# A change to a kernel

A Trainium2 kernel in raw Bass. Each change is traced through the code before it is run; then its result is given, and at the end why.

## The inputs

From the reference program:

~~~python
D_MODEL = 1024
BATCH = 1
SEQ = 1024
DEPTH = 1
N_MIXERS = 2
MLSTM_HEADS = 4
MLSTM_DK = 128
MLSTM_DV = D_MODEL // MLSTM_HEADS
MLSTM_CHUNK = 128
QK_WIDTH = MLSTM_HEADS * MLSTM_DK
V_WIDTH = MLSTM_HEADS * MLSTM_DV
N_GATE_COLS = 4 * MLSTM_HEADS
MLSTM_IN_WIDTH = 2 * QK_WIDTH + 2 * V_WIDTH + N_GATE_COLS
FORGET_BIAS = 3.0
POOL_WINDOWS = (2, 4, 8, 16)
POOL_GROUPS = len(POOL_WINDOWS)
POOL_GROUP_WIDTH = D_MODEL // POOL_GROUPS
D_FF = 4 * D_MODEL
PLE_DIM = 256
N_MLSTM_LAYERS = (DEPTH + N_MIXERS - 1) // N_MIXERS
N_POOL_LAYERS = DEPTH // N_MIXERS
EPS = 1e-6
RWKV_HEADS = 8
RWKV_HEAD_DIM = 64
RWKV_WIDTH = RWKV_HEADS * RWKV_HEAD_DIM
DECAY_LORA = 64
ICLR_LORA = 64
GN_EPS = 64e-5
ATT_HEADS = 8
ATT_HEAD_DIM = 64
ATT_WIDTH = ATT_HEADS * ATT_HEAD_DIM
KV_LATENT = 128
IDX_HEADS = 8
IDX_HEAD_DIM = 64
TOPK_MAX = 256
Q_BLOCK = 128
NUM_BUCKETS = 32
MAX_DISTANCE = 128
NORM_EPS = 1e-6
N_SHIFT = 3 * RWKV_WIDTH + DECAY_LORA + ICLR_LORA
N_IN = sum(COL_SIZES)
def setup_inputs(seed=0):
    out = dict(first_inputs(seed))
    for name, value in second_inputs(seed + 1).items():
        if name != "x":
            out[name + "_2"] = value
    return out
def setup_inputs(seed=0):
    import zlib
    import numpy as np
    out = dict(_drawn_inputs(seed))
    spreads = {}
    factors = {'norm_ple': 8.0,
     'ple_gate_b': 8.0,
     'ada_b_2': 5.023,
     'norm_g_2': 4.541,
     'w2_2': 5.173,
     'a0_2': 2.76,
     'k_k_2': 74.681,
     'k_a_2': 3.061,
     'lnx_g_2': 58.431,
     'lnx_b_2': 200.0,
     'kv_norm_g_2': 8.0,
     'w_uk_2': 4.048,
     'rel_bias_2': 23.42}
    for name, (base, spread) in spreads.items():
        noise = np.random.default_rng([zlib.crc32(name.encode()), seed]).standard_normal(out[name].shape)
        drawn = base * np.exp(spread * noise) if base else spread * noise
        out[name] = __import__('jax').numpy.asarray(drawn.astype(out[name].dtype))
    for name, factor in factors.items():
        out[name] = (out[name] * factor).astype(out[name].dtype)
    return out
~~~

## The kernel

This version passes the check below. Parts that the changes do not touch are left out, as marked.

~~~python
import numpy as np
import concourse.bass as bass
from concourse import mybir
from concourse.alu_op_type import AluOpType as ALU
F32 = mybir.dt.float32
F32R = mybir.dt.float32r
ACT = mybir.ActivationFunctionType
AX = mybir.AxisListType.X
P = 128
T = 1024
D = 1024
HALF = 512
# ... lines 13 to 22 left out
RP = 4
RL = 64
LEVELS = 6
GN_EPS = 64e-5
# ... lines 27 to 34 left out
PARAMS = [("norm_mix", 8), ("norm_mlp", 8), ("norm_ple", 8), ("norm_final", 8), ("head_norm", 8),
          ("ple_gate_b", 8), ("c", 8), ("ada_b", 24), ("norm_g", 8), ("mu", 13), ("w0", 4), ("a0", 4),
          ("k_k", 4), ("k_a", 4), ("r_k", 4), ("lnx_g", 4), ("lnx_b", 4), ("kv_norm", 1),
# ... lines 38 to 42 left out
CONSTS = [("ident", 128), ("ones", 128), ("head_ones", 128), ("causal", 128), ("mask_fwd", 128),
          ("mask_bwd", 128), ("mask_ra", 128), ("levels", LEVELS * RL), ("level0t", RL),
          ("eye2", RL)]
# ... lines 46 to 55 left out
def constant_tile():
# ... lines 57 to 61 left out
    put("ident", (i == j).astype(np.float32))
    put("ones", np.ones((P, P), np.float32))
    put("head_ones", (i // RL == j // RL).astype(np.float32))
# ... lines 65 to 67 left out
    il, t = i % RL, np.arange(RL)[None, :]
# ... lines 69 to 110 left out
class Stream:
    def __init__(self, nc, m, name):
        S = new_semaphore(nc)
# ... lines 114 to 158 left out
    def half_products(self, pe, n, s, hf, tiles):
        m, nc = self.m, self.nc
        for k, (bank, xh, xl, first, final) in enumerate(tiles):
# ... lines 162 to 167 left out
    def multiply(self, pe, units, hi, lo):
        def unit(n, s):
# ... lines 170 to 174 left out
        with pe.Fori(0, units // 2) as i:
            for s in range(2):
                unit(i * 2 + s, s)
        if units % 2:
            unit(units - 1, 0)
    def drain(self, eng, hf, units, take, credit=2, per_unit=None):
# ... lines 181 to 220 left out
        S = new_semaphore(nc)
# ... lines 222 to 243 left out
    def half_product(self, pe, n, bank, hf, hi, lo, taken, before, ready=None):
# ... lines 245 to 258 left out
def load_scan_rows(sp, m, d, c, q):
    src = m.d["scan_rows"][q, scan_row(d, c):scan_row(d, c) + MH].rearrange("r t -> (r t)")
    sp.dma_start(m.tmp[:, 2 * q + d, :], src.partition_broadcast(P)).then_inc(m.rows_loaded[q][d], 16)
def mlstm_front(nc, m):
    S = new_semaphore(nc)
# ... lines 264 to 269 left out
    summed, variance, rooted, inverse = S("in_summed"), S("in_variance"), S("in_rooted"), S("in_inverse")
# ... lines 271 to 283 left out
    gates = m.tmp[0:16, 0:2, :]
    rows = [m.tmp[0:64, n, 0:256] for n in range(8)]
# ... lines 286 to 303 left out
    with nc.Block() as block:
# ... lines 305 to 361 left out
        def _(pe):
            def turn_values(n):
                pe.wait_ge(taken, 2 * n + 2)
                for hf in range(2):
                    if n > V1:
                        pe.wait_ge(v_copied, 2 * (n - V1) + hf - 1)
                    for c in range(4):
                        last = nc.tensor.transpose(m.ps[:, 6 + hf, c * P:(c + 1) * P],
                                                   m.chunk(VSLOT + n % 4, slice(hf * HALF + c * P, hf * HALF + (c + 1) * P)), m.const("ident"))
                    last.then_inc(v_turned, 1)
            def turn_keys(c):
# ... lines 373 to 376 left out
                for h in range(MH):
                    last = nc.tensor.transpose(m.ps[:, 6 + c % 2, h * P:(h + 1) * P],
                                               m.chunk(QK + MH + h, slice(c * L, (c + 1) * L)), m.const("ident"))
# ... lines 380 to 388 left out
            for n in range(2, FRONT):
                for hf in range(2):
                    j = 2 * n + hf
                    st.half_product(pe, n, bank(n, hf), hf, XF, XR, taken, j - BANKS + 1)
                    if n == 2:
# ... lines 394 to 396 left out
                        nc.tensor.matmul(m.ps[:, 6 + hf, :], m.const("ones"), even[:, half(hf)], start=True, stop=True
                                         ).then_inc(summed, 1)
# ... lines 399 to 406 left out
                if n == 11:
                    pe.wait_ge(v_copied, 16)
                    pe.wait_ge(exp_ready, 4)
                    for q, r in enumerate((g, w, em)):
                        nc.tensor.transpose(m.ps[:, 6, 64 * q:64 * q + 64], r, m.const("ident")[0:64, 0:64]
                                            ).then_inc(turned, 1)
        @block.scalar
        def _(act):
# ... lines 415 to 431 left out
            for hf in range(2):
                act.wait_ge(variance, hf + 1)
                nc.scalar.activation(m.rmix[:, half(hf)], m.rmix[:, half(hf)], ACT.Sqrt).then_inc(rooted, 1)
# ... lines 435 to 463 left out
        def _(pool):
# ... lines 465 to 475 left out
            for n in range(2, FRONT):
                if n + 2 < FRONT:
                    st.lo(pool, n + 2)
                if n == 4:
                    nc.gpsimd.memset(m.values[:, :, :, DV:DV + 1], 1.0).then_inc(zeroed, 1)
                    pool.wait_ge(summed, 2)
# ... lines 482 to 484 left out
        def _(dve):
# ... lines 486 to 503 left out
            for hf in range(2):
                dve.wait_ge(summed, hf + 1)
                nc.vector.tensor_scalar(m.rmix[:, half(hf)], m.ps[:, 6 + hf, :], 1.0 / D, EPS, ALU.mult, ALU.add).then_inc(variance, 1)
            for hf in range(2):
                dve.wait_ge(rooted, hf + 1)
                nc.vector.reciprocal(m.rmix[:, half(hf)], m.rmix[:, half(hf)]).then_inc(inverse, 1)
                dve.wait_ge(inverse, hf + 1)
# ... lines 511 to 517 left out
            for n in range(1, FRONT):
# ... lines 519 to 560 left out
                if n == 12:
                    dve.wait_ge(turned, 3)
                    nc.vector.tensor_copy(m.gcols[:], m.ps[:, 6, 0:192].rearrange("p (a b) -> p a b", a=3)
# ... lines 564 to 568 left out
def mlstm_scan(nc, m):
# ... lines 570 to 572 left out
    mxb = [m.tmp[:, d, :] for d in range(2)]
    qi = [m.tmp[:, 2 + d, :] for d in range(2)]
    arg = [m.tmp[:, 4 + d, :] for d in range(2)]
    prob = [m.tmp[:, 6 + d, :] for d in range(2)]
# ... lines 577 to 581 left out
    S = new_semaphore(nc)
# ... lines 583 to 602 left out
    with nc.Block() as block:
# ... lines 604 to 621 left out
        def _(pool):
            for u, (d, c, s) in enumerate(units):
# ... lines 624 to 626 left out
                mask = m.const("mask_bwd" if d else "mask_fwd").unsqueeze(1).to_broadcast([P, MH, L])
# ... lines 628 to 636 left out
        def _(act):
            def decays(u):
# ... lines 639 to 641 left out
                for h in range(MH):
                    a = arg[d][:, h * L:(h + 1) * L]
                    ins = nc.scalar.activation(a, a, ACT.Exp, bias=m.gcols[:, 0, r + h:r + h + 1], scale=-1.0)
# ... lines 645 to 651 left out
            for u, (d, c, s) in enumerate(units):
# ... lines 653 to 656 left out
                for h in range(MH):
                    r = scan_row(d, c) + h
                    ins = nc.scalar.mul(wv[d][:, h, :], m.values[:, c, h, :], m.gcols[:, 1, r:r + 1])
# ... lines 660 to 666 left out
        def _(pe):
# ... lines 668 to 683 left out
            for u, (d, c, s) in enumerate(units):
# ... lines 685 to 704 left out
        def _(dve):
# ... lines 706 to 713 left out
            def normalizers(u):
# ... lines 715 to 719 left out
                nc.vector.scalar_tensor_tensor(x, norm, 1.0, m.gcols[:, 2, r:r + MH], ALU.mult, ALU.max).then_inc(den_step, 1)
# ... lines 721 to 723 left out
                nc.vector.reciprocal(x, x).then_inc(den_ready, 1)
# ... lines 725 to 768 left out
def block_one_tail(nc, m):
    S = new_semaphore(nc)
# ... lines 771 to 781 left out
    summed, variance, rooted, inverse = S("norm_summed"), S("norm_variance"), S("norm_rooted"), S("norm_inverse")
# ... lines 783 to 797 left out
    R = [m.tmp[:, hf, :] for hf in range(2)]
    sq = [m.tmp[:, 2 + q, :] for q in range(2)]
    S1 = [m.tmp[:, 4 + hf, :] for hf in range(2)]
    S2 = [m.tmp[:, 6 + hf, :] for hf in range(2)]
# ... lines 802 to 805 left out
    ss = m.gcols[:, 0, 0:NC * MH]
    hot, relb, brow = m.xtra[0:32, 0:NDIST], m.xtra[0:32, NDIST:NDIST + AH], m.xtra[0:AH, HALF:HALF + NDIST]
    ckv_r = [m.tmp[:, 2 + hf, :] for hf in range(2)]
# ... lines 809 to 822 left out
    with nc.Block() as block:
        @block.sync
        def _(sp):
# ... lines 826 to 834 left out
            def after_attention_unit(i):
# ... lines 836 to 847 left out
                elif i == 10:
                    sp.wait_ge(bias_stored, 16)
                    sp.dma_start(m.d["bias_copies"], m.d["bias_rows"].unsqueeze(1).to_broadcast([AH, P, NDIST])
# ... lines 851 to 882 left out
        def _(pe):
# ... lines 884 to 889 left out
            def token_sums(bank, tile):
                return nc.tensor.matmul(m.ps[:, bank, :], m.const("ones"), tile, start=True, stop=True)
            def turn_heads(f):
                for hf in range(2):
# ... lines 894 to 897 left out
                    for c in range(4):
                        last = nc.tensor.transpose(m.ps[:, 4 + q % 4, c * P:(c + 1) * P],
                                                   m.chunk(HS + 4 * hf + c, slice(f * P, (f + 1) * P)), m.const("ident"))
# ... lines 901 to 921 left out
            for g in range(FF_GROUPS):
                for q in range(KT):
                    n = M0 + g * G + q
                    if g == 0 and q == 0:
                        st.half_product(pe, n, 0, 0, NH_T, NL_T, taken, 2 * n - 3, tiles_ready(n_lo, 0))
                        for hf in range(2):
                            pe.wait_ge(x_added, 2 * KT - 3 + hf)
                            token_sums(4 + hf, S1[hf]).then_inc(summed, 1)
# ... lines 930 to 932 left out
                for q in range(KT):
                    n = M0 + g * G + KT + q
                    full(n, HH_T, HL_T, (lambda hf, g=g: tiles_ready(hid_lo, hf, g * G)) if q == 0 else None)
                    if g == 2 and q == 0:
                        pe.wait_ge(ada_added, PIECES)
                        for c in range(3 * KT):
                            last = nc.tensor.matmul(m.ps[:, 6, c:c + 1], acc[:, c * P:(c + 1) * P], m.const("ones")[:, 0:1],
# ... lines 940 to 958 left out
            for i in range(2 * KT):
# ... lines 960 to 963 left out
                if i == 1:
                    for h in range(2):
                        pe.wait_ge(x2_added, 2 * KT - 3 + h)
                        token_sums(6 + h, S1[h]).then_inc(summed, 1)
# ... lines 968 to 974 left out
            def turn(bank, chunk, hf, done):
                for t in range(4):
                    last = nc.tensor.transpose(m.ps[:, bank, t * P:(t + 1) * P],
                                               m.chunk(chunk, slice(hf * HALF + t * P, hf * HALF + (t + 1) * P)), m.const("ident"))
# ... lines 979 to 990 left out
            def after_unit(i):
                hf, u = divmod(i, NA)
                if u == 2:
                    pe.wait_ge(ckv_squared, hf + 1)
                    nc.tensor.matmul(m.ps[:, 4, :], m.const("ones"), ckv_r[hf], start=True, stop=True).then_inc(ckv_summed, 1)
# ... lines 996 to 1021 left out
        def _(act):
            def square_and_round(j, before, squared, added, done, gain):
# ... lines 1024 to 1029 left out
                nc.scalar.activation(sq[hf] if k else S1[hf], x, ACT.Square).then_inc(squared, 1)
            def root(tile, ready, count, done):
                act.wait_ge(ready, count)
                nc.scalar.activation(tile, tile, ACT.Sqrt).then_inc(done, 1)
# ... lines 1034 to 1051 left out
            for n in range(W0):
# ... lines 1053 to 1056 left out
                if n == 2:
                    act.wait_ge(h_steps, 1)
                    nc.scalar.activation(ss, ss, ACT.Sqrt).then_inc(h_rooted, 1)
# ... lines 1060 to 1070 left out
            for hf in range(2):
                root(R[hf], variance, hf + 1, rooted)
# ... lines 1073 to 1109 left out
            for h in range(2):
                root(R[h], variance, 3 + h, rooted)
# ... lines 1112 to 1151 left out
        def _(pool):
            def add_square(j, before, squared, added):
                k, hf = divmod(j - before, 2)
                if k:
                    pool.wait_ge(squared, 2 * k + hf + 1)
# ... lines 1157 to 1212 left out
        def _(dve):
# ... lines 1214 to 1218 left out
            def token_factor(base, bank, added):
                for hf in range(2):
                    dve.wait_ge(summed, base + hf + 1)
                    nc.vector.tensor_scalar(R[hf], m.ps[:, bank + hf, :], 1.0 / D, EPS, ALU.mult, ALU.add).then_inc(variance, 1)
                for hf in range(2):
                    dve.wait_ge(rooted, base + hf + 1)
                    nc.vector.reciprocal(R[hf], R[hf]).then_inc(inverse, 1)
                dve.wait_ge(inverse, base + 2)
# ... lines 1227 to 1243 left out
            for n in range(W0):
# ... lines 1245 to 1252 left out
                if n == 2:
                    dve.wait_ge(h_rooted, 1)
                    nc.vector.reciprocal(ss, ss).then_inc(h_steps, 1)
                    dve.wait_ge(h_steps, 2)
                if n in (2, 3):
                    for c in range(4 * n - 8, 4 * n - 4):
                        hc = m.chunk(HS + c).rearrange("p (h v) -> p h v", h=MH)
                        nc.vector.tensor_tensor(hc, hc, ss[:, c * MH:(c + 1) * MH].unsqueeze(2).to_broadcast([P, MH, DV]),
# ... lines 1261 to 1352 left out
            def join_inverse(hf):
                for q, tile in enumerate((S2[hf], S1[hf])):
                    dve.wait_ge(j_rooted, 2 * hf + q + 1)
                    nc.vector.reciprocal(tile, tile).then_inc(j_inverse, 1)
# ... lines 1357 to 1368 left out
            def latent_steps(hf, u):
# ... lines 1370 to 1372 left out
                if u == 4:
                    dve.wait_ge(ckv_rooted, hf + 1)
                    nc.vector.reciprocal(ckv_r[hf], ckv_r[hf]).then_inc(ckv_inverse, 1)
# ... lines 1376 to 1445 left out
def index_scores(nc, m):
    S = new_semaphore(nc)
# ... lines 1448 to 1450 left out
    with nc.Block() as block:
# ... lines 1452 to 1477 left out
        def _(act):
            for i, (b, h) in enumerate(units):
# ... lines 1480 to 1488 left out
        def _(dve):
            for i, (b, h) in enumerate(units):
# ... lines 1491 to 1499 left out
                if h == AH - 1:
                    dve.wait_ge(relu_used, i + 1)
                    nc.vector.tensor_tensor(acc[:, n - P:n], acc[:, n - P:n], m.const("causal"), ALU.add).then_inc(masked, 1)
# ... lines 1503 to 1506 left out
HN_ORDER = [12] + [n for p in range(RP) for n in [4 + p, p, 8 + p] + OTHERS[5 * p:5 * p + 5]] + OTHERS[5 * RP:]
# ... lines 1508 to 1514 left out
def select_and_project(nc, m):
    S = new_semaphore(nc)
# ... lines 1517 to 1520 left out
    kk_raw, squared, summed, clamped, rooted = S("kk_raw"), S("kk_squared"), S("kk_summed"), S("kk_clamped"), S("kk_rooted")
    inverse, kk_ready, factor_ready, neg_ready = S("kk_inverse"), S("kk_ready"), S("key_factor"), S("rate_negated")
# ... lines 1523 to 1530 left out
    top8 = m.gcols[:, 0, 0:8]
    ROUNDS = TOPK // 8
    HALVES = 2 * HN_UNITS
    K, R, KK, A, W, C = [m.chunk(c) for c in (PK, PR_, PKK, PA, PW_, PC)]
# ... lines 1535 to 1537 left out
    LONG = 14 * RL
# ... lines 1539 to 1542 left out
    def mixed(unit):
        n = HN_ORDER.index(unit)
        return mixes.index(n) + 1, [R, K, V, LO][unit // 4]
    def key_mix(p):
        return 3 * p + 2
    with nc.Block() as block:
# ... lines 1549 to 1585 left out
        def _(pool):
# ... lines 1587 to 1591 left out
            for j in range(HALVES):
# ... lines 1593 to 1613 left out
                if p is not None:
                    pool.wait_ge(e2_ready, p + 1)
                    nc.gpsimd.tensor_tensor(R, R, X, ALU.mult).then_inc(r_ready, 1)
                    nc.gpsimd.tensor_copy(m.pl[:, p, :], X[:, RL - 1:T:RL]).then_inc(ends_ready, 1)
# ... lines 1618 to 1622 left out
        def _(pe):
# ... lines 1624 to 1632 left out
            def head_sums(done):
                for hf in range(2):
                    nc.tensor.matmul(m.ps[:, 4 + hf, :], m.const("head_ones"), X[:, half(hf)], start=True, stop=True
                                     ).then_inc(done, 1)
            for j in range(HALVES):
                st.half_product(pe, j // 2, j % 4, j % 2, NH, NL, taken, j - 3)
                p = group_at(j, 1)
                if p is not None:
                    lora(p, 1)
                    pe.wait_ge(squared, p + 1)
                    if p:
                        pe.wait_ge(bonus_out, 2 * p)
                    head_sums(summed)
# ... lines 1646 to 1654 left out
        def _(act):
            def drain_mixed(j):
                n, hf = divmod(j, 2)
                unit = HN_ORDER[n]
                q, dst = mixed(unit)
                if q == 1:
                    act.wait_ge(consts_ready, 3)
                else:
                    act.wait_ge(shifted, q - 1)
                    if unit % 4:
                        act.wait_ge([r_stored, rk_stored, bonus_stored][unit // 4], 16 * (unit % 4))
                nc.scalar.mul(dst[:, half(hf)], m.ps[:, j % 4, :], rest_mu[:, unit:unit + 1]).then_inc(mixed_raw, 1)
                nc.scalar.mul(S1[:, 1 + hf * HALF:1 + (hf + 1) * HALF], m.ps[:, j % 4, :], m.par("mu", unit)).then_inc(taken, 1)
            def drain_plain(j):
# ... lines 1669 to 1672 left out
                nc.scalar.activation(m.tmp[:, i % 2, :], m.ps[:, j % 4, :], HN_FUNCS[HN_ORDER[n]]).then_inc(taken, 1)
                act.wait_ge(taken, j + 1)
                act.dma_start(m.d["hn_out"][HN_ORDER[n], hf], m.tmp[:, i % 2, :]).then_inc(stored[i % 2], 16)
# ... lines 1676 to 1680 left out
            for j in range(HALVES):
# ... lines 1682 to 1693 left out
                if p is not None:
# ... lines 1695 to 1699 left out
                    nc.scalar.activation(X, KK, ACT.Square).then_inc(squared, 1)
# ... lines 1701 to 1706 left out
                if p is not None:
                    act.wait_ge(clamped, 2 * (p + 1))
                    nc.scalar.activation(X, X, ACT.Sqrt).then_inc(rooted, 1)
# ... lines 1710 to 1738 left out
        def _(dve):
            def clamp(p):
                for hf in range(2):
                    dve.wait_ge(summed, 2 * p + hf + 1)
                    nc.vector.tensor_scalar(X[:, half(hf)], m.ps[:, 4 + hf, :], 1e-24, None, ALU.max).then_inc(clamped, 1)
            def normalize_keys(p):
                dve.wait_ge(rooted, p + 1)
                for hf in range(2):
                    nc.vector.reciprocal(X[:, half(hf)], X[:, half(hf)]).then_inc(inverse, 1)
                dve.wait_ge(inverse, 2 * (p + 1))
# ... lines 1749 to 1765 left out
            nc.vector.memset(keep[:, 0:LONG:RL], 0.0).then_inc(keep_ready, 1)
# ... lines 1767 to 1788 left out
def sparse_attention(nc, m):
    S = new_semaphore(nc)
# ... lines 1791 to 1810 left out
    with nc.Block() as block:
        @block.sync
        def _(sp):
            for g, dst in enumerate((RK, RV, RB)):
# ... lines 1815 to 1825 left out
        def _(pe):
# ... lines 1827 to 1836 left out
            def turn(u):
# ... lines 1838 to 1843 left out
                for kb in range(b + 1):
                    last = nc.tensor.transpose(m.ps[:, 4 + kb // 4, (kb % 4) * P:(kb % 4 + 1) * P],
                                               s[u % 3][:, kb * P:(kb + 1) * P], m.const("ident"))
# ... lines 1847 to 1867 left out
            def turn_outputs(b):
                pe.wait_ge(o_scaled, b + 1)
                pe.wait_ge(olat_ready, min(AH * (b + 1) + 1, len(units)))
                for q in range(4):
                    last = nc.tensor.transpose(m.ps[:, 6, q * P:(q + 1) * P], otok[:, q * P:(q + 1) * P], m.const("ident"))
                last.then_inc(o_turned, 1)
            N = len(units)
            scores(0)
            for u in range(N + 3):
                if u + 1 < N:
                    scores(u + 1)
                if u < N:
# ... lines 1880 to 1882 left out
                if 1 <= u <= N:
                    values(u - 1)
                if 2 <= u < N + 2:
                    output(u - 2)
        @block.scalar
        def _(act):
# ... lines 1889 to 1904 left out
            for u, (b, h) in enumerate(units):
# ... lines 1906 to 1919 left out
        def _(pool):
            for b in range(NB):
# ... lines 1922 to 1928 left out
                nc.gpsimd.tensor_tensor(bsel[b % 2][:, :, 256 - w:], bwin[:, :, 256 - w:],
                                        sel[:, n - w:n].unsqueeze(1).to_broadcast([P, AH, w]), ALU.add).then_inc(biased, 1)
        @block.vector
        def _(dve):
# ... lines 1933 to 1935 left out
            nc.vector.tensor_scalar(sel0[:, P:2 * P], m.const("causal"), -1.0, DROP, ALU.is_lt, ALU.mult).then_inc(sel_ready, 1)
# ... lines 1937 to 1961 left out
            def scale(b):
                dve.wait_ge(exp_ready, AH * (b + 1))
                rec.done(nc.vector.reciprocal(recip, sums[b % 2]))
# ... lines 1965 to 1967 left out
                nc.vector.tensor_tensor(otok.rearrange("p (h d) -> p h d", h=AH),
                                        m.ps[:, 7, :].rearrange("p (h d) -> p h d", h=AH),
                                        recip.unsqueeze(2).to_broadcast([P, AH, 64]), ALU.mult).then_inc(o_scaled, 1)
# ... lines 1971 to 1982 left out
def rwkv_scan(nc, m):
    S = new_semaphore(nc)
# ... lines 1985 to 1997 left out
    both = t[:, 0:1024].rearrange("p (q x) -> p q x", q=2)
    inv, invt = both[:, 0, :], both[:, 1, :]
# ... lines 2000 to 2003 left out
    eye = m.const("eye2")
# ... lines 2005 to 2010 left out
    def cell(p):
        return slice(p * RL, p * RL + RL)
    def keys(c, p, hh):
        return m.chunk((RB, RK)[c % 2] + p, slice(c // 2 * P + 64 * hh, c // 2 * P + 64 * hh + 64))
    def values(c, p, hh, rows=slice(None)):
# ... lines 2016 to 2023 left out
    def chunk_cols(c):
        return slice(RL * c, RL * c + RL)
    groups = [(p, par) for p in range(RP) for par in range(2)]
    z_loaded, gb_loaded, attn_gated, attn_hi, attn_lo = S("attn_z_loaded"), S("gb_loaded"), S("attn_gated"), S("attn_hi"), S("attn_lo")
    with nc.Block() as block:
# ... lines 2029 to 2041 left out
        def _(pe):
            def chunk_products(i):
                for par in range(2):
# ... lines 2045 to 2047 left out
                    for p in range(RP):
                        for q, g in enumerate((RB, RK)):
# ... lines 2050 to 2054 left out
            def turn(i):
                A, B = banks(i)
                for par in range(2):
                    pe.wait_ge(mats_masked, 4 * i + par + 1)
                    for p in range(RP):
                        for q, g in enumerate((RB, RK)):
                            last = nc.tensor.matmul(m.ps[tile64(par ^ q), A + par, p * P:(p + 1) * P],
                                                    m.chunk(g + p, chunk_cols(2 * i + par)), m.const("ident"),
# ... lines 2063 to 2065 left out
                for g, at in ((RA, 0), (RV, 256)):
                    for p, par in groups:
                        for hh in range(2):
                            o = tile64(par ^ hh if g == RA else 1 - par)
                            last = nc.tensor.matmul(m.ps[o, B + hh, at + p * RL:at + (p + 1) * RL],
# ... lines 2071 to 2086 left out
            def level(i, l):
# ... lines 2088 to 2099 left out
                for hh in range(2):
# ... lines 2101 to 2104 left out
                    for p in range(RP):
                        for q in (1, 0) if l < LEVELS - 1 else (1,):
                            for par in range(2):
# ... lines 2108 to 2110 left out
                                last = nc.tensor.matmul(m.ps[tile64(par) if q == 0 else o, bank, at + p * RL:at + (p + 1) * RL],
# ... lines 2112 to 2191 left out
        def _(pool):
            nc.gpsimd.memset(st, 0.0).then_inc(zero_state, 1)
            lv = m.const("level0t").unsqueeze(1).to_broadcast([P, RP, RL])
            for i in range(NPAIR):
# ... lines 2196 to 2199 left out
                for n, (par, hh) in enumerate(((0, 0), (0, 1), (1, 0), (1, 1))):
# ... lines 2201 to 2207 left out
                nc.gpsimd.tensor_tensor(invt.rearrange("p (a b) -> p a b", b=RL), x0.rearrange("p (a b) -> p a b", b=RL),
                                        eye.unsqueeze(1).to_broadcast([P, 2 * RP, RL]), ALU.add).then_inc(invt_ready, 1)
# ... lines 2210 to 2257 left out
        def _(dve):
            def by_pair(ap):
                return ap.rearrange("p (a x) -> p a x", a=RP)
            def by_head(ap):
                return ap.rearrange("p (a b) -> p a b", b=RL)
            def mask_products(i):
                ra = m.const("mask_ra").unsqueeze(1).to_broadcast([P, RP, P])
                for n, (par, hh) in enumerate(((0, 0), (0, 1), (1, 0), (1, 1))):
# ... lines 2266 to 2268 left out
            def first_inverse(i):
                for h in range(2):
                    dve.wait_ge(y1, 2 * LEVELS * i + h + 1)
                    nc.vector.tensor_tensor(by_head(inv[:, 256 * h:256 * h + 256]), by_head(m.ps[:, rows_bank(i, h), 0:256]),
                                            eye.unsqueeze(1).to_broadcast([P, RP, RL]), ALU.add).then_inc(first_rows, 1)
            def mask_level(i, l):
                lv = m.const("levels")[:, l * RL:(l + 1) * RL].unsqueeze(1).to_broadcast([P, RP, RL])
# ... lines 2276 to 2278 left out
                                            ).then_inc(y1_masked, 1)
            def grow(i, l):
                q = 0 if l < LEVELS - 1 else 1
                for h in range(2):
                    dve.wait_ge(ty, 2 * (GROWS * i + l - 1) + h + 1)
                    x = both[:, q:2, 256 * h:256 * h + 256]
                    if h == 0:
                        y = m.ps[:, 3 - rows_bank(i, 0), 256 * q:512].rearrange("p (q x) -> p q x", q=2 - q)
                    else:
                        y = m.ps[:, 1:3, 0:256] if l < LEVELS - 1 else m.ps[:, 3 - rows_bank(i, 1):4 - rows_bank(i, 1), 0:256]
                    nc.vector.tensor_tensor(x, x, y, ALU.add).then_inc(t_grown, 1)
            def add_u(c):
                i, r = c // 2, tile64(c % 2)
                dve.wait_ge(uv_copied, 2 * i + 2)
                dve.wait_ge(u_ready, c + 1)
                nc.vector.tensor_tensor(all_values(c, r), m.ps[r, 4:6, 0:256].rearrange("r b (a x) -> r b a x", a=RP),
                                        heads(uv[:, i % 2, :])[r], ALU.add).then_inc(u_added, 1)
            def add_state_and_output(c):
                dve.wait_ge(s_ready, c + 1)
                nc.vector.tensor_tensor(st, st, by_pair(m.ps[:, 7, 0:256]), ALU.add).then_inc(s_added, 1)
                dve.wait_ge(s_added, c + 1)
                nc.vector.tensor_tensor(st, st, m.pl[:, :, c:c + 1].to_broadcast([P, RP, RL]), ALU.mult
                                        ).then_inc(s_scaled, 1)
                dve.wait_ge(y_ready, c + 1)
                dve.wait_ge(rs_copied, c + 1)
                y = m.chunk(RC, chunk_cols(c), n=RP)
                nc.vector.tensor_tensor(y, y, by_pair(m.ps[:, 6, 256:512]), ALU.add).then_inc(y_added, 1)
            dve.wait_ge(zero_state, 1)
            for i in range(NPAIR):
                mask_products(i)
                if i:
                    add_u(2 * i - 2)
                first_inverse(i)
                if i:
                    add_state_and_output(2 * i - 2)
                mask_level(i, 1)
                grow(i, 1)
                if i:
                    add_u(2 * i - 1)
                mask_level(i, 2)
                grow(i, 2)
                if i:
                    add_state_and_output(2 * i - 1)
                for l in range(3, LEVELS):
                    mask_level(i, l)
                    grow(i, l)
            for c in (2 * NPAIR - 2, 2 * NPAIR - 1):
                add_u(c)
                add_state_and_output(c)
F_GA, F_X, F_Z, F_BONUS, F_HI = 0, 8, 12, 8, 20
GB_AT = [24, 25, 26, 27, 32, 33, 34, 35]
MERGED_HI = [28, 29, 30, 31, 36, 37, 38, 39]
YB_LO, YB_HI = 28, 36
Z_AT = 32
PASS = KT // 2
FINISH_HALVES = [4] * (2 * PASS) + [1] * (2 * KT)
def load_projected(sp, m, n, chunk, loaded):
    sp.dma_start(m.chunk(chunk).rearrange("p (h t) -> p h t", h=2), m.d["hn_out"][n].rearrange("h p t -> p h t")
                 ).then_inc(loaded, 16)
def finish_weights(m, n):
    if n < 2 * PASS:
        return m.d["w_pab"][1 - n // PASS][n % PASS]
    return m.d["w_o"][(n - 2 * PASS) % KT]
def finish_outputs(nc, m, out):
    S = new_semaphore(nc)
    st = m.finish
    JA, JO = 4 * PASS, 8 * PASS
    N = 2 * RP
    unit = [divmod(n, 2) for n in range(N)]
    bonus_loaded, z_loaded, ga_loaded = [S(f"bonus_loaded{p}") for p in range(RP)], S("z_loaded"), [S(f"ga_loaded{k}") for k in range(KT)]
    x_loaded = [S(f"residual_loaded{k}") for k in range(KT)]
    meaned, centred, squared, summed, var, rooted = [S("gn_" + x) for x in ("mean", "centred", "squared", "summed", "var", "rooted")]
    inverse, normed, bonus_ready, gn_sum, gn_gated = S("gn_inverse"), S("gn_normed"), S("bonus_biased"), S("gn_bonus_added"), S("gn_gated")
    y_hi, y_lo = S("rwkv_hi"), S("rwkv_lo")
    taken, merged, m_hi, m_lo = S("finish_bank_taken"), S("merged"), S("merged_hi"), S("merged_lo")
# ... lines 2354 to 2360 stand in the diff
    def rwkv(p, hf):
        return m.chunk(RC + p, half(hf))
    def pair_product(pe, j, n, out_chunk, hf, hi, lo, ready=None):
        s, nn = n % SLOTS, out_chunk % 2
        pe.wait_ge(st.lo_ready, n + 1)
# ... lines 2366 to 2372 stand in the diff
            w = slice((nn * 4 + k) * P, (nn * 4 + k + 1) * P)
            o = m.ps[:, j % 8, :]
            nc.tensor.matmul(o, m.hi4[:, s, w], m.rounded(hi + k, half(hf)), start=(k == 0), stop=False)
            nc.tensor.matmul(o, m.hi4[:, s, w], m.rounded(lo + k, half(hf)), start=False, stop=False)
            last = nc.tensor.matmul(o, m.lo4[:, s, w], m.rounded(hi + k, half(hf)), start=False, stop=(k == 3))
        last.then_inc(st.products, 1)
    with nc.Block() as block:
        @block.sync
        def _(sp):
            for p in range(RP):
                for hf in range(2):
                    sp.dma_start(m.chunk(F_BONUS + p, half(hf)), m.d["bonus"][2 * p + hf]).then_inc(bonus_loaded[p], 16)
            st.load(sp, 2, finish_weights(m, 2))
            st.load(sp, 3, finish_weights(m, 3))
            for k in range(4):
                load_projected(sp, m, 13 + k, F_Z + k, z_loaded)
            sp.wait_ge(summed, N)
            for k in range(KT):
                load_projected(sp, m, 21 + k, F_GA + k, ga_loaded[k])
            for n in range(SLOTS, 2 * PASS):
                st.load(sp, n, finish_weights(m, n))
            sp.wait_ge(gn_gated, N)
            for k in range(KT):
                sp.dma_start(m.chunk(F_X + k), m.d["residual"][k]).then_inc(x_loaded[k], 16)
            for n in range(2 * PASS, st.units):
                st.load(sp, n, finish_weights(m, n))
            for hf in range(2):
                for k in range(KT):
                    sp.wait_ge(o_scaled, hf * KT + k + 1)
                    sp.dma_start(out[k][:, half(hf)], m.chunk(F_X + k, half(hf))).then_inc(o_stored, 16)
            sp.wait_ge(o_stored, 16 * 2 * KT)
        @block.tensor
        def _(pe):
            for n, (p, hf) in enumerate(unit):
# ... lines 2407 to 2413 stand in the diff
                    pair_product(pe, j, c // 2, c, hf, YB_HI, YB_LO)
            for c in range(KT):
                for hf in range(2):
                    j = JA + 2 * c + hf
                    pair_product(pe, j, PASS + c // 2, c, hf, F_HI, RC,
                                 (lambda k: pe.wait_ge(y_lo, 2 * k + hf + 1)) if c == 0 else None)
            def last_sums(hf):
                pe.wait_ge(o_added, (KT - 1) * (hf + 1))
                nc.tensor.matmul(m.ps[:, 4 + hf, :], m.const("ones"), S1[hf], start=True, stop=True).then_inc(o_summed, 1)
            for i in range(2 * KT):
                hf, u = divmod(i, KT)
                n, j = 2 * PASS + i, JO + i
                pe.wait_ge(st.lo_ready, n + 1)
                pe.wait_ge(taken, j - 3 if i >= 4 else j - 7)
                for k in range(KT):
                    if i == 0 or i == KT:
                        pe.wait_ge(m_lo, 2 * k + hf + 1)
                    w, o, s = slice(k * P, (k + 1) * P), m.ps[:, j % 4, :], n % SLOTS
                    hi, lo = MERGED_HI[k], GB_AT[k]
                    nc.tensor.matmul(o, m.hi4[:, s, w], m.rounded(hi, half(hf)), start=(k == 0), stop=False)
                    nc.tensor.matmul(o, m.hi4[:, s, w], m.rounded(lo, half(hf)), start=False, stop=False)
                    last = nc.tensor.matmul(o, m.lo4[:, s, w], m.rounded(hi, half(hf)), start=False, stop=(k == KT - 1))
                last.then_inc(st.products, 1)
                if i == KT + 1:
                    pe.wait_ge(taken, JO)
                    last_sums(0)
            last_sums(1)
        @block.scalar
        def _(act):
            def bonus_bias(p):
                act.wait_ge(bonus_loaded[p], 32)
                b = m.chunk(F_BONUS + p)
                nc.scalar.activation(b, b, ACT.Identity, bias=m.par("lnx_b", p)).then_inc(bonus_ready, 1)
            def rounded_rwkv(n):
                p, hf = unit[n]
                act.wait_ge(gn_gated, n + 1)
                nc.scalar.copy(m.rounded(F_HI + p, half(hf)), rwkv(p, hf)).then_inc(y_hi, 1)
            def rounded_merged(c):
                for hf in range(2):
                    act.wait_ge(merged, 2 * c + hf + 1)
                    nc.scalar.copy(m.rounded(MERGED_HI[c], half(hf)), m.chunk(GB_AT[c], half(hf))).then_inc(m_hi, 1)
            def square_out(i):
                hf, u = divmod(i, KT)
                act.wait_ge(taken, JO + i + 1)
                before = (KT - 1) * hf + max(u - 2, 0)
                if u and before:
                    act.wait_ge(o_added, before)
                nc.scalar.activation(osq[u % 2] if u else S1[hf], m.chunk(F_X + u, half(hf)), ACT.Square).then_inc(o_squared, 1)
            def last_root(hf):
                act.wait_ge(o_var, hf + 1)
                nc.scalar.activation(R[hf], R[hf], ACT.Sqrt).then_inc(o_rooted, 1)
            st.hi(act, 0)
            for n, (p, hf) in enumerate(unit):
# ... lines 2467 to 2475 stand in the diff
            st.hi(act, 3)
            for n in range(N):
                rounded_rwkv(n)
                if n % 2 and 4 + n // 2 < 6:
                    st.hi(act, 4 + n // 2)
            for c in range(KT):
                if c < 2:
                    st.hi(act, PASS + 2 + c)
                if c:
                    rounded_merged(c - 1)
                if c in (4, 5):
                    st.hi(act, 2 * PASS + c - 4)
            rounded_merged(KT - 1)
            st.hi(act, 2 * PASS + 2)
            st.hi(act, 2 * PASS + 3)
            for i in range(2 * KT):
                if i + 4 < 2 * KT:
                    st.hi(act, 2 * PASS + i + 4)
                square_out(i)
                if i == KT + 3:
                    last_root(0)
            last_root(1)
        @block.gpsimd
        def _(pool):
            def add_bonus(n):
                p, hf = unit[n]
                pool.wait_ge(normed, n + 1)
                pool.wait_ge(bonus_ready, p + 1)
                nc.gpsimd.tensor_tensor(rwkv(p, hf), rwkv(p, hf), m.chunk(F_BONUS + p, half(hf)), ALU.add).then_inc(gn_sum, 1)
            def gate_rwkv(n):
                p, hf = unit[n]
                pool.wait_ge(gn_sum, n + 1)
                if n == 0:
                    pool.wait_ge(z_loaded, 64)
                nc.gpsimd.tensor_tensor(rwkv(p, hf), rwkv(p, hf), m.chunk(F_Z + p, half(hf)), ALU.mult).then_inc(gn_gated, 1)
            def add_merged(c):
                for hf in range(2):
                    pool.wait_ge(taken, JA + 2 * c + hf + 1)
                    g = m.chunk(GB_AT[c], half(hf))
                    nc.gpsimd.tensor_tensor(g, g, m.chunk(F_GA + c, half(hf)), ALU.add).then_inc(merged, 1)
            def add_square(i):
                hf, u = divmod(i, KT)
                if u:
                    pool.wait_ge(o_squared, i + 1)
                    if u > 1:
                        pool.wait_ge(o_added, (KT - 1) * hf + u - 1)
                    nc.gpsimd.tensor_tensor(S1[hf], S1[hf], osq[u % 2], ALU.add).then_inc(o_added, 1)
            st.lo(pool, 0)
            st.lo(pool, 1)
            st.lo(pool, 2)
            st.lo(pool, 3)
            for n in range(N):
                add_bonus(n)
                gate_rwkv(n)
                if n % 2 and 4 + n // 2 < 6:
                    st.lo(pool, 4 + n // 2)
            for c in range(KT):
                if c < 2:
                    st.lo(pool, PASS + 2 + c)
                if c:
                    add_merged(c - 1)
                if c in (4, 5):
                    st.lo(pool, 2 * PASS + c - 4)
            add_merged(KT - 1)
            st.lo(pool, 2 * PASS + 2)
            st.lo(pool, 2 * PASS + 3)
            for i in range(2 * KT):
                if i + 4 < 2 * KT:
                    st.lo(pool, 2 * PASS + i + 4)
                add_square(i)
        @block.vector
        def _(dve):
            def take_attention(j):
                c, hf = divmod(j, 2)
                g = m.chunk(GB_AT[c], half(hf))
                dve.wait_ge(st.products, j + 1)
                nc.vector.tensor_tensor(g, m.ps[:, j % 8, :], g, ALU.mult).then_inc(taken, 1)
            def rest_of_rwkv(n):
                p, hf = unit[n]
                dve.wait_ge(y_hi, n + 1)
                nc.vector.tensor_tensor(m.rounded(RC + p, half(hf)), rwkv(p, hf), m.rounded(F_HI + p, half(hf)).bitcast(F32),
                                        ALU.subtract).then_inc(y_lo, 1)
            def rest_of_merged(c):
                for hf in range(2):
                    dve.wait_ge(m_hi, 2 * c + hf + 1)
                    g = m.chunk(GB_AT[c], half(hf))
                    nc.vector.tensor_tensor(m.rounded(GB_AT[c], half(hf)), g, m.rounded(MERGED_HI[c], half(hf)).bitcast(F32),
                                            ALU.subtract).then_inc(m_lo, 1)
            for n, (p, hf) in enumerate(unit):
# ... lines 2565 to 2579 stand in the diff
                    take_attention(2 * n - 3)
                    rest_of_rwkv(n - 2)
            take_attention(2 * N - 4)
            take_attention(2 * N - 3)
            rest_of_rwkv(N - 2)
            take_attention(2 * N - 2)
            take_attention(2 * N - 1)
            rest_of_rwkv(N - 1)
            for c in range(KT):
                dve.wait_ge(ga_loaded[c], 16)
                for hf in range(2):
                    j = JA + 2 * c + hf
                    g = m.chunk(F_GA + c, half(hf))
                    dve.wait_ge(st.products, j + 1)
                    nc.vector.tensor_tensor(g, m.ps[:, j % 8, :], g, ALU.mult).then_inc(taken, 1)
                if c >= 2:
                    rest_of_merged(c - 2)
            rest_of_merged(KT - 2)
            rest_of_merged(KT - 1)
            def last_variance(hf):
                dve.wait_ge(o_summed, hf + 1)
                nc.vector.tensor_scalar(R[hf], m.ps[:, 4 + hf, :], 1.0 / D, EPS, ALU.mult, ALU.add).then_inc(o_var, 1)
            def last_inverse(hf):
                dve.wait_ge(o_rooted, hf + 1)
                nc.vector.reciprocal(R[hf], R[hf]).then_inc(o_inverse, 1)
                dve.wait_ge(o_inverse, hf + 1)
            def scaled(hf, k):
                x = m.chunk(F_X + k, half(hf))
                nc.vector.scalar_tensor_tensor(x, x, m.par("final_g", k), R[hf], ALU.mult, ALU.mult).then_inc(o_scaled, 1)
            for i in range(2 * KT):
                hf, u = divmod(i, KT)
                j = JO + i
                x = m.chunk(F_X + u, half(hf))
                if hf == 0:
                    dve.wait_ge(x_loaded[u], 16)
                dve.wait_ge(st.products, j + 1)
                nc.vector.scalar_tensor_tensor(x, m.ps[:, j % 4, :], m.mod[:, 16 + u:17 + u], x, ALU.mult, ALU.add).then_inc(taken, 1)
                if i == KT + 2:
                    last_variance(0)
                if i == KT + 3:
                    last_inverse(0)
                if i > KT + 3:
                    for k in range(2 * (i - KT - 4), 2 * (i - KT - 3)):
                        scaled(0, k)
            last_variance(1)
            last_inverse(1)
            for k in range(KT):
                scaled(1, k)
INPUTS = [("xT", (KT, P, T)), ("pT", (2, P, T)), ("params", (P, NPARAM)), ("consts", (P, NCONST)),
          ("hot", (32, NDIST)), ("w_in", (25, P, 1024)), ("w_out", (8, P, 1024)), ("w_mlp", (64, P, 1024)),
          ("w_pgate", (8, P, 1024)), ("w_ple", (8, P, 256)), ("w_ada", (KT, P, 3 * D)),
          ("w_att", (10, P, 1024)), ("w_hn", (HN_UNITS, P, 1024)), ("w_pab", (2, PASS, P, 1024)),
          ("w_o", (8, P, 1024)), ("w_ukT", (P, 4, P)), ("w_uv", (P, 512)), ("w_lora", (RP, P, 2 * P)),
          ("rel_bias", (32, AH))]
SCRATCH = [("gates", (4, NC, MH, L)), ("ends", (64, 2)), ("mprev", (64,)), ("scan_rows", (2, 64, L)),
           ("decay", (64,)), ("bias_rows", (AH, NDIST)), ("bias_copies", (AH, P, NDIST)), ("bonus", (8, P, HALF)), ("residual", (KT, P, T)),
           ("hn_out", (HN_UNITS, 2, P, HALF)), ("scan_in", (5 * RP, P, T))]
def build(nc, stop=None):
    m = Mem()
    m.d = {}
    for name, shape in INPUTS:
        m.d[name] = nc.dram_tensor(name, list(shape), F32, kind="ExternalInput").ap()
    for name, shape in SCRATCH:
        m.d[name] = nc.dram_tensor("scratch_" + name, list(shape), F32).ap()
    out = nc.dram_tensor("out", [KT, P, T], F32, kind="ExternalOutput").ap()
    def sb(name, shape):
        return nc.alloc_sbuf_tensor(name, shape, F32)
    def rounded(name, shape, offset):
        return nc.alloc_sbuf_tensor_at(name, shape, F32R, offset=offset)
    sb("pad", [P, -(nc.sbuf_base // 4) % 8 + 8])
    at = nc.sbuf_base
    m.wbuf = sb("wbuf", [P, 2 * SLOTS, 1024])
    regions = [sb(f"region{q}", [P, 8, T]) for q in range(5)]
    regions_r = [rounded(f"region{q}_rounded", [P, 8, T], at + 4 * (2 * SLOTS + 8 * q) * 1024) for q in range(5)]
    m.w_hi = rounded("weights_hi", [P, 2, 1024], at + 4 * 2048)
    m.w_lo = rounded("weights_lo", [P, 2, 1024], at + 4 * 4096)
    m.lo4 = rounded("weights_lo_in_place", [P, SLOTS, 1024], at)
    m.hi4 = rounded("weights_hi_by_slot", [P, SLOTS, 1024], at + 4 * SLOTS * 1024)
    def view(stores):
        def chunk(c, cols=slice(None), rows=slice(None), n=None, plus=None):
            store, k = stores[c // 8], c % 8
            if n is not None:
                return store[rows, k:k + n, cols]
            return store[rows, k if plus is None else plus + k, cols]
        return chunk
    m.chunk, m.rounded = view(regions), view(regions_r)
    m.tmp = sb("tmp", [P, 8, HALF])
    m.xtra = sb("xtra", [P, 3 * HALF])
    m.rmix = m.xtra[:, 0:T]
    m.params = sb("par", [P, NPARAM])
    m.consts = sb("con", [P, NCONST])
    m.gcols = sb("gcols", [P, 3, 64])
# ... lines 2672 to 2675 left out
    m.ps = nc.alloc_psum_tensor("ps", [P, 8, HALF], F32)
# ... lines 2677 to 2679 left out
    m.tflat = m.tmp[:].rearrange("p a b -> p (a b)")
# ... lines 2681 to 2686 left out
    m.const = lambda name: m.consts[:, CCOL[name]:CCOL[name] + dict(CONSTS)[name]]
    m.par = lambda name, k: m.params[:, PCOL[name] + k:PCOL[name] + k + 1]
# ... lines 2689 to 2713 left out
def layout(inp):
# ... lines 2715 to 2725 left out
    src = {"norm_mix": "norm_mix", "norm_mlp": "norm_mlp", "norm_ple": "norm_ple", "norm_final": "norm_final",
           "head_norm": "mlstm_head_norm", "ple_gate_b": "ple_gate_b", "c": "c_2", "ada_b": "ada_b_2",
           "norm_g": "norm_g_2", "mu": "shift_mu_2", "w0": "w0_2", "a0": "a0_2", "k_k": "k_k_2", "k_a": "k_a_2",
           "r_k": "r_k_2", "lnx_g": "lnx_g_2", "lnx_b": "lnx_b_2", "kv_norm": "kv_norm_g_2", "final_g": "final_g_2"}
    par = np.zeros((P, NPARAM), np.float32)
# ... lines 2731 to 2768 left out
~~~

## The check

Each version is built for the chip and then run in the instruction-level simulator with its race detector on. The run must end, and the outputs must be finite and agree with the reference within bounds. A version can fail by a data race, a semaphore race, a deadlock, NaN or inf, wrong values, a read of memory that it has not written, or a refusal by the build. The simulator fills memory that was never written with NaN and refuses most reads of bytes that still belong to an earlier tile.

## Change 1, to the kernel above

~~~diff
--- before.py
+++ after.py
@@ -2354,7 +2354,8 @@
     o_squared, o_added, o_summed, o_var, o_rooted = S("out_squared"), S("out_square_added"), S("out_summed"), S("out_variance"), S("out_rooted")
     o_inverse, o_scaled, o_stored = S("out_inverse"), S("out_scaled"), S("out_stored")
     gsq = [m.chunk(F_GA + n // 2, half(n % 2)) for n in range(N)]
-    rt = [m.tmp[:, n, :] for n in range(N)]
+    gn_stat, gn_spread = m.gcols[:, 0, 0:8 * N], S("gn_spread")
+    heads_of = m.const("head_ones")[:, 0:P:RL]
     osq = [m.tmp[:, q, :] for q in range(2)]
     S1 = [m.tmp[:, 2 + hf, :] for hf in range(2)]
     R = [m.tmp[:, 4 + hf, :] for hf in range(2)]
@@ -2366,7 +2367,7 @@
         if j >= 8:
             pe.wait_ge(taken, j - 7)
         else:
-            pe.wait_ge(var, N)
+            pe.wait_ge(normed, j + 1)
         for k in range(4):
             if ready is not None:
                 ready(k)
@@ -2407,7 +2408,16 @@
                 nc.tensor.matmul(m.ps[:, n, :], m.const("head_ones"), rwkv(p, hf), start=True, stop=True).then_inc(meaned, 1)
             for n in range(N):
                 pe.wait_ge(squared, n + 1)
-                nc.tensor.matmul(m.ps[:, n, :], m.const("head_ones"), gsq[n], start=True, stop=True).then_inc(summed, 1)
+                for t in range(4):
+                    last = nc.tensor.matmul(m.ps[:, 0, 8 * n + 2 * t:8 * n + 2 * t + 2], gsq[n][:, t * P:(t + 1) * P], heads_of,
+                                            start=True, stop=True)
+                last.then_inc(summed, 1)
+            pe.wait_ge(inverse, 1)
+            for n in range(N):
+                for t in range(4):
+                    both = gn_stat[:, 8 * n + 2 * t:8 * n + 2 * t + 2].unsqueeze(2).to_broadcast([P, 2, RL])
+                    last = nc.tensor.matmul(m.ps[:, n, t * P:(t + 1) * P], both, m.const("ident"), start=True, stop=True)
+                last.then_inc(gn_spread, 1)
             for c in range(KT):
                 for hf in range(2):
                     j = 2 * c + hf
@@ -2467,9 +2477,8 @@
                 act.wait_ge(centred, n + 1)
                 nc.scalar.activation(gsq[n], rwkv(p, hf), ACT.Square).then_inc(squared, 1)
             st.hi(act, 1)
-            for n in range(N):
-                act.wait_ge(var, n + 1)
-                nc.scalar.activation(rt[n], rt[n], ACT.Sqrt).then_inc(rooted, 1)
+            act.wait_ge(var, 1)
+            nc.scalar.activation(gn_stat, gn_stat, ACT.Sqrt).then_inc(rooted, 1)
             for p in range(RP):
                 bonus_bias(p)
             st.hi(act, 2)
@@ -2565,15 +2574,13 @@
                 dve.wait_ge(meaned, n + 1)
                 nc.vector.scalar_tensor_tensor(rwkv(p, hf), m.ps[:, n, :], -1.0 / RL, rwkv(p, hf), ALU.mult, ALU.add
                                                ).then_inc(centred, 1)
-            for n in range(N):
-                dve.wait_ge(summed, n + 1)
-                nc.vector.tensor_scalar(rt[n], m.ps[:, n, :], 1.0 / RL, GN_EPS, ALU.mult, ALU.add).then_inc(var, 1)
-            dve.wait_ge(squared, N)
+            dve.wait_ge(summed, N)
+            nc.vector.tensor_scalar(gn_stat, m.ps[:, 0, 0:8 * N], 1.0 / RL, GN_EPS, ALU.mult, ALU.add).then_inc(var, 1)
+            dve.wait_ge(rooted, 1)
+            nc.vector.reciprocal(gn_stat, gn_stat).then_inc(inverse, 1)
             for n, (p, hf) in enumerate(unit):
-                dve.wait_ge(rooted, n + 1)
-                nc.vector.reciprocal(rt[n], rt[n]).then_inc(inverse, 1)
-                dve.wait_ge(inverse, n + 1)
-                nc.vector.scalar_tensor_tensor(rwkv(p, hf), rwkv(p, hf), m.par("lnx_g", p), rt[n], ALU.mult, ALU.mult
+                dve.wait_ge(gn_spread, n + 1)
+                nc.vector.scalar_tensor_tensor(rwkv(p, hf), rwkv(p, hf), m.par("lnx_g", p), m.ps[:, n, :], ALU.mult, ALU.mult
                                                ).then_inc(normed, 1)
                 if n >= 2:
                     take_attention(2 * n - 4)
~~~

### Trace

1. The hunks, in order.
- Names: `rt` (eight `m.tmp` slots) goes away. `gn_stat = m.gcols[:, 0, 0:8 * N]`, semaphore `gn_spread` and `heads_of` (head_ones columns 0 and 64) arrive.
- `pair_product`: for j < 8 the wait `var, N` becomes `normed, j + 1`.
- PE: the squared sums become 32 small matmuls into bank 0, columns 8n+2t. Then a wait on `inverse` 1, and 32 spreading matmuls into banks 0 to 7.
- ACT: eight square roots become one, in place on `gn_stat`, after `var` 1.
- DVE: eight variance steps become one; one reciprocal; the wait `squared, N` goes; each scaling step waits `gn_spread, n + 1` and reads `m.ps[:, n, :]`.

2. Shapes. `N = 2 * RP` = 8, so `gn_stat` is 64 columns of `gcols` `[P, 3, 64]`, an exact fit. The last sum, n = 7 and t = 3, writes columns 62 to 63. `heads_of` takes columns 0 and 64 of 128, shape [128, 2]: the first is one where i // 64 is 0, the second where it is 1. With gsq columns t·128 to t·128+127 stationary, the output is [128 tokens, 2 heads], the sum of squares over each head. This agrees with the old head_ones sum, laid out by token.

3. Spread. The stationary operand is `gn_stat[...]` broadcast to [P, 2, 64], 128 columns, against `ident`. Output row h·64+r, column k, is the statistic of token k and head h. That is the value the old `rt[n]` held in that place. A broadcast stationary operand has a zero element step with partitions still from dim 0; the Trainium skill's SBUF page says later dims are element steps along the partition, which this satisfies. Whether the builder takes a three-dimensional stationary operand here is not fixed by a printed line, so a small doubt remains.

4. Does bank 0 collide while sums are written? The PE sum for n waits `pe.wait_ge(squared, n + 1)`. ACT squares after `act.wait_ge(centred, n + 1)`, and the DVE centring of n = 0 is what reads bank 0. So `squared` 1 means bank 0 has been read. Later centrings read banks 1 to 7 only, so no engine shares bank 0. Each sum is one matmul with `start=True, stop=True`; the Trainium skill's PSUM page says this clears bits over the bank but not data, so earlier columns keep their values. DVE reads bank 0 after `summed` 8, which is all 32 matmuls, since only the last of each four increments and PE matmuls complete in program order.

5. Are the spread banks free? PE waits `inverse` 1. That follows `rooted` 1, `var` 1 and DVE's read of bank 0. Banks 1 to 7 were read by the centrings, covered by `squared` 8. The ordering holds through waits on each engine.

6. Removed waits. `dve.wait_ge(squared, N)` kept the scaling from overwriting rwkv while ACT squared it. `summed` 8 requires `squared` 8 on PE, so DVE is still ordered after ACT. The DVE wait on `inverse` between reciprocal and scaling is gone, but the scaling no longer reads `gn_stat`; it reads PSUM after `gn_spread`, which PE reaches only after `inverse`. The scaling has one PSUM tensor input, one SBUF tensor and one SBUF scalar, which is legal for VectorE. SP's `sp.wait_ge(summed, N)` before loading F_GA over gsq still means all eight groups have been consumed.

7. Bank reuse by attention products. `pair_product` with j < 8 writes bank j after `normed` j+1, and the scaling of n = j was the last reader of bank j. The protection is exact. But does the counter get far enough, given what DVE does between scalings?

8. DVE order per n: wait `gn_spread` n+1, scaling (increments `normed` to n+1), then for n ≥ 2 `take_attention(2 * n - 4)`, `take_attention(2 * n - 3)`, `rest_of_rwkv(n - 2)`. Each `take_attention(j)` does `dve.wait_ge(st.products, j + 1)`. `st.products` gains one per `pair_product`, by `last.then_inc(st.products, 1)`; the first phase uses j = 2c + hf in order.

9. By hand.
- n = 0, 1: `normed` reaches 2. PE may run j = 0 and 1.
- n = 2: `normed` 3. Takes j = 0 and 1 need `products` 2; those products need `normed` 2. Satisfied.
- n = 3: `normed` 4. Takes j = 2 and 3; product 3 needs `normed` 4. Satisfied, with nothing to spare.
- n = 4: `normed` 5. Take j = 4 needs `products` 5; product 4 needs `normed` 5, satisfied. Take j = 5 needs `products` 6; product 5 waits `normed` 6.

10. Can anything else raise `normed` to 6? Only the scaling at n = 5 does so, and on DVE it stands after `take_attention(5)`. The Trainium skill's TensorE page describes ScalarE and VectorE queues as strict FIFO, so it cannot pass the wait. Can `products` reach 6 without product 5? Each product increments once and PE issues them in order, so the count stops at 5. The old gate, `var` N, was met before any scaling, so it had no such link. The cycle is therefore: DVE waits for `products` 6, PE sits in `pair_product` j = 5 waiting for `normed` 6.

11. Other parties. POOL's `add_bonus(5)` needs `normed` 6, so it never runs, nor do `gate_rwkv(5)`, ACT's `rounded_rwkv(5)` and the rest. None of them feeds the two waits. The weights for product 5 (unit c // 2 = 1) do not matter to the cycle.

12. Weighing. The sums, spread and bank orders close. The one build doubt is the broadcast stationary operand, which is only possible. The PE and DVE cycle at j = 5 occurs on every schedule, so the expected end is a hang at the fifth scaling step.

Verdict before the run: it deadlocks (chance of passing: 3 in 100).

### Result

The version was refused by the build.

~~~text
AssertionError: matmul: the stationary operand (lhsT) lowers to [[192, 128], [1, 2], [0, 64]], which must be a [K, M] pattern with exactly one free dimension (got 3 dims including the partition dim); slice or rearrange lhsT so its free dims merge (the compiler back end: "RHS AP can only have one free dimension")
  line 2718, in build: stage()
  line 2713, in <lambda>: ("finish", lambda: finish_outputs(nc, m, out)),
  line 2405, in finish_outputs: @block.tensor
  line 2419, in _: last = nc.tensor.matmul(m.ps[:, n, t * P:(t + 1) * P], both, m.const("ident"), start=True, stop=True)
~~~

## Trying a fix

The builder refuses `both` as lhsT. `gn_stat[:, 8n+2t:8n+2t+2].unsqueeze(2).to_broadcast([P, 2, RL])` lowers to [[192, 128], [1, 2], [0, 64]]: 192 is the gcols row of 3 * 64, followed by two heads and 64 repeats. Steps 1 and 0 cannot merge, and a stationary operand may have only one free dimension. The spreading matmul added by the change sets it off. A repair can supply 128 contiguous columns; the `m.tmp` slots that `rt` vacated hold all 64 * 64 = 4096, with index (8n+2t+h) * 64 + r equal to slot n, column 128t+64h+r. The cycle of steps 9 and 10 also needs a cure: `take_attention(5)` stands before scaling 5, while product 5 waits for `normed` 6. All scalings must precede the takes, because the early takes are what close that cycle.

~~~diff
--- before.py
+++ after.py
@@ -2413,8 +2413,8 @@
                                             start=True, stop=True)
                 last.then_inc(summed, 1)
-            pe.wait_ge(inverse, 1)
+            pe.wait_ge(inverse, 2)
             for n in range(N):
                 for t in range(4):
-                    both = gn_stat[:, 8 * n + 2 * t:8 * n + 2 * t + 2].unsqueeze(2).to_broadcast([P, 2, RL])
+                    both = m.tmp[:, n, t * P:(t + 1) * P]
                     last = nc.tensor.matmul(m.ps[:, n, t * P:(t + 1) * P], both, m.const("ident"), start=True, stop=True)
                 last.then_inc(gn_spread, 1)
@@ -2579,12 +2579,15 @@
             dve.wait_ge(rooted, 1)
             nc.vector.reciprocal(gn_stat, gn_stat).then_inc(inverse, 1)
+            dve.wait_ge(inverse, 1)
+            nc.vector.tensor_copy(m.tflat.rearrange("p (a b) -> p a b", b=RL),
+                                  gn_stat.unsqueeze(2).to_broadcast([P, 8 * N, RL])).then_inc(inverse, 1)
             for n, (p, hf) in enumerate(unit):
                 dve.wait_ge(gn_spread, n + 1)
                 nc.vector.scalar_tensor_tensor(rwkv(p, hf), rwkv(p, hf), m.par("lnx_g", p), m.ps[:, n, :], ALU.mult, ALU.mult
                                                ).then_inc(normed, 1)
-                if n >= 2:
-                    take_attention(2 * n - 4)
-                    take_attention(2 * n - 3)
-                    rest_of_rwkv(n - 2)
+            for n in range(2, N):
+                take_attention(2 * n - 4)
+                take_attention(2 * n - 3)
+                rest_of_rwkv(n - 2)
             take_attention(2 * N - 4)
             take_attention(2 * N - 3)
~~~

The stationary operand becomes one contiguous run of 128. PE starts spreading at `inverse` 2, after the copy, and the later writes to `m.tmp` follow `taken`. The eight scalings wait only for `gn_spread`, so `normed` reaches 8 without any product, and the takes and remainders keep their old order. The remaining risks are the broadcast copy and the two-column moving operand, both close to patterns already used, and left-out lines that might still need `m.tmp` or `gcols`. Chance of passing: 86 in 100.

The patched version passed the check.

The run confirms that the contiguous operand builds and that the patched version passes, though it was not run on a chip. It cures the refusal. "All scalings must precede the takes" is too strong: by step 9 takes 0 to 4 are satisfied in their places. The hoist gives up the alternation of takes with scalings, and the 4096-element copy takes back `m.tmp`. No run tested the operand repair or the hoist alone.

## Why change 1 failed

The rule that decides the case comes from the message: lhsT must be a [K, M] pattern with exactly one free dimension. The assertion stops the build at the first such call, before any wait matters. Before the change the statistics were summed with `m.const("head_ones")` as the stationary operand, a plain slice of 128 columns, and no spreading matmul existed.

On a chip. The build refuses this version, so no program exists and nothing reaches a chip.

The trace in hindsight. Step 3 reached the right operand and went wrong. It took the SBUF page's statement that later dims are element steps along the partition as enough, and left "a small doubt". That statement settles where bytes are read, not how many free dims lhsT may have. The printed `unsqueeze(2).to_broadcast([P, 2, RL])` shows two free dims that do not merge; the form of a [K, M] stationary operand was the check to make.

Step 12 then ranked the hang above a refusal, which is met first because a refused build runs nothing.

Steps 8 to 10 stand on recount, but no run showed their hang: the failing version was refused, and the patched version puts all eight scalings before any `take_attention`, so that cycle is absent.

To carry over. When a change makes a new view, broadcast or not, the stationary operand of a matmul, write out its lowered pattern and check that the free dims merge into one. Weigh that operand check before any run-time hang, since a refused build never reaches the waits.
